# A change to a kernel

A Trainium2 kernel in raw Bass. Each change is traced through the code before it is run; then its result is given, and at the end why.

## The inputs

From the reference program:

~~~python
D_MODEL = 1024
BATCH = 1
SEQ = 256
DEPTH = 1
CONV_CH = 512
CONV_WIDTH = 31
N_HEADS = 8
N_KV_HEADS = 2
HEAD_DIM = 64
WINDOW = 128
ATTN_BLOCK = 128
N_GROUPS = 4
EXPERTS_PER_GROUP = 8
N_EXPERTS = N_GROUPS * EXPERTS_PER_GROUP
EXPERT_TOP_K = 2
D_FF_EXPERT = 512
MOE_BLOCK = 128
NORM_EPS = 1e-6
Q_DIM = N_HEADS * HEAD_DIM
KV_DIM = N_KV_HEADS * HEAD_DIM
IN_COLS = 2 * CONV_CH + Q_DIM + 2 * KV_DIM + 2 * D_MODEL
GRID_W = 64
CTX_LEN = 256
EPS = 1e-6
AXIS_ROPE_DIM = HEAD_DIM // 2
ROPE_THETA = 10000.0
Q_BLOCK = 128
HY_DIM = D_MODEL // 2
HY_ORDER = 2
HY_SHORT = 3
HY_EMB_BANDS = 16
HY_EMB_DIM = 1 + 2 * HY_EMB_BANDS
HY_FFN = 64
HY_FAST_DECAY = 0.3
HY_SLOW_DECAY = 1.5
HY_TARGET = 1e-2
Q_DIM_2 = N_HEADS * HEAD_DIM
KV_DIM_2 = N_KV_HEADS * HEAD_DIM
HY_COLS = (HY_ORDER + 1) * HY_DIM
GATE_COLS = 2 * D_MODEL
IN_COLS_2 = Q_DIM_2 + 2 * KV_DIM_2 + HY_COLS + GATE_COLS
PEER_HEADS = 8
PEER_N_KEYS = 128
PEER_N_EXPERTS = PEER_N_KEYS * PEER_N_KEYS
PEER_DK = 256
def setup_inputs(seed=0):
    out = dict(first_inputs(seed))
    for name, value in second_inputs(seed + 1).items():
        if name != "x":
            out[name + "_2"] = value
    return out
def setup_inputs(seed=0):
    import zlib
    import numpy as np
    out = dict(_drawn_inputs(seed))
    spreads = {}
    factors = {'g_mix': 2.696,
     'ln_conv_b': 3.033,
     'sinks': 3.08,
     'b_group': 4.952,
     'b_expert': 3.096,
     'norm_mix_g_2': 5.067,
     'norm_ffn_g_2': 23.96,
     'q_norm_g_2': 23.706,
     'k_norm_g_2': 27.862,
     'hy_conv_b_2': 4.854,
     'hf_b1_2': 5.451,
     'hf_b2_2': 5.047,
     'hf_b3_2': 3.728,
     'hf_freq_2': 8.0,
     'final_norm_g_2': 7.849,
     'b_dw': 3.029,
     'ln_conv_g': 4.182}
    for name, (base, spread) in spreads.items():
        noise = np.random.default_rng([zlib.crc32(name.encode()), seed]).standard_normal(out[name].shape)
        drawn = base * np.exp(spread * noise) if base else spread * noise
        out[name] = __import__('jax').numpy.asarray(drawn.astype(out[name].dtype))
    for name, factor in factors.items():
        out[name] = (out[name] * factor).astype(out[name].dtype)
    return out
~~~

## The kernel

This version passes the check below. Parts that the changes do not touch are left out, as marked.

~~~python
from contextlib import ExitStack
import numpy as np
import concourse.bass as bass
from concourse import mybir
P = 128
F32 = mybir.dt.float32
I32 = mybir.dt.int32
U32 = mybir.dt.uint32
ALU = mybir.AluOpType
ACT = mybir.ActivationFunctionType
AX = mybir.AxisListType
T = 256
NT = T // P
D = 1024
KD = D // P
CH = 512
KC = CH // P
TAPS = 31
HEADS, KV, HD = 8, 2, 64
EXPERTS, GROUPS, PER_GROUP = 32, 4, 8
FF = 512
CAP = 64
BLOCKS = T // CAP
EXTRA = 2 * T // CAP
SLOTS = 6
PIECE = 4096
STEPS = EXPERTS // 2
MAXSTEPS = (EXPERTS + EXTRA) // 2
ROWS = (EXPERTS + EXTRA) * CAP
PH, PKEYS, PTOP = 8, 128, 16
PICKS = PH * PTOP
ROWBUFS = 8
EPS = 1e-6
SLOPES = [2.0 ** (-8.0 * (h + 1) / HEADS) for h in range(HEADS)]
MASKED = 1.0e30
def shape_constants():
# ... lines 37 to 54 left out
    sign = np.tile(np.concatenate([-np.ones(16), np.ones(16)]), 2)
# ... lines 56 to 66 left out
    c["c_iota"] = np.tile(np.arange(EXPERTS, dtype=np.float32), (P, 1))
    return c
def build(nc, A, out):
    ctx = ExitStack()
    with ctx:
        def sb(name, shape, dt=F32):
            return ctx.enter_context(nc.sbuf_tensor(name, shape, dt))
        def sem(name):
            return ctx.enter_context(nc.semaphore(name))
        psum = ctx.enter_context(nc.psum_tensor("psum", [P, 8, 512], F32))
        ring = sb("ring", [P, SLOTS, PIECE])
        resid = sb("resid", [P, NT, D])
        scratch = sb("scratch", [P, NT, D])
        tok2 = sb("tok2", [P, NT, D])
        actT = sb("actT", [P, KD, T])
# ... lines 82 to 92 left out
        before = sb("before", [P, P])
# ... lines 94 to 108 left out
        epscol = sb("epscol", [P, 1])
# ... lines 110 to 158 left out
        Y = arena2[:, 2048:4096].rearrange("p (k c) -> p k c", c=CH)
# ... lines 160 to 162 left out
        pqT = arena2[:, :].rearrange("p (c t) -> p c t", t=T)
        keysT = spec[:, 0, :, :, :].rearrange("p a b c -> p (a b c)").rearrange("p (c n) -> p c n", n=P)
        cand = spec[:, 1, :, :, :].rearrange("p a b c -> p (a b c)")
        S = arena1[:, 0:4096].rearrange("p (t c n) -> p t c n", t=NT, n=P)
        qflat = qT[:, :, :].rearrange("p c t -> p (c t)")
        vflat = vtok[:, :, :].rearrange("p c t -> p (c t)")
        aflat = attnT[:, :, :].rearrange("p c t -> p (c t)")
        top_v = qflat[:, 0:512].rearrange("p (t c k) -> p t c k", t=NT, k=PTOP)
        top_i = qflat[:, 512:1024].bitcast(U32).rearrange("p (t c k) -> p t c k", t=NT, k=PTOP)
        top_f = kflat[:, 0:512].rearrange("p (t c k) -> p t c k", t=NT, k=PTOP)
        best = kflat[:, 512:768].rearrange("p (t h k) -> p t h k", t=NT, k=PTOP)
        where = kflat[:, 768:1024].bitcast(U32).rearrange("p (t n) -> p t n", t=NT)
        wi = vflat[:, 0:256].bitcast(U32).rearrange("p (t n) -> p t n", t=NT)
        wf = vflat[:, 256:512].rearrange("p (t n) -> p t n", t=NT)
        dots = aflat[:, 0:256].rearrange("p (t n) -> p t n", t=NT)
        gates = aflat[:, 256:512].rearrange("p (t n) -> p t n", t=NT)
        rowid = aflat[:, 512:768].bitcast(I32).rearrange("p (t n) -> p t n", t=NT)
        rowf = aflat[:, 768:1024].rearrange("p (t n) -> p t n", t=NT)
        rows = ring[:, 0:2, :].rearrange("p s (b d) -> p (s b) d", d=D)
        g2row, flrow = ring[:, 5, 0:D], ring[:, 5, D:2 * D]
        dotjunk = actT[:, 0:4, :].rearrange("p c t -> p (c t)")
        cur = sb("cur", [P, ROWBUFS], I32)
        dot8 = sb("dot8", [P, ROWBUFS])
        xs = nc.dram_tensor("moe_rows_in", (ROWS + P, D), F32, kind="Internal").ap()
        ys = nc.dram_tensor("moe_rows_out", (ROWS, D), F32, kind="Internal").ap()
        bank_full = [sem(f"bank_full{b}") for b in range(8)]
# ... lines 189 to 202 left out
        def ev(name):
            if name not in events:
                events[name] = sem(name)
            return events[name]
        def kpiece(w, c0, n=512):
            return w[:, c0:c0 + n].rearrange("(k p) n -> p k n", p=P)
        w_in, w_in2, ada = A["w_in"][0], A["w_in_2"][0], A["ada_w_2"][0]
# ... lines 210 to 226 left out
        pieces2 = [("q", kpiece(w_in2, 0)), ("kv", kpiece(w_in2, CH, 2 * KV * HD)),
                   ("hy0", kpiece(w_in2, h0)), ("hy1", kpiece(w_in2, h0 + CH)), ("hy2", kpiece(w_in2, h0 + 2 * CH)),
                   ("o0", A["w_attn_out_2"][0].rearrange("(k p) n -> p k n", p=P)),
                   ("g00", kpiece(w_in2, g2)), ("g01", kpiece(w_in2, g2 + 512)),
                   ("o1", A["w_hy_out_2"][0].rearrange("(k p) n -> p k n", p=P)),
                   ("g10", kpiece(w_in2, g2 + D)), ("g11", kpiece(w_in2, g2 + D + 512)),
                   ("m4", kpiece(ada, 2048)), ("m5", kpiece(ada, 2560)),
                   ("wo0", kpiece(A["w_out_2"][0], 0)), ("wo1", kpiece(A["w_out_2"][0], 512)),
                   ("keys", None),
                   ("pq0", kpiece(A["peer_wq_2"][0], 0)), ("pq1", kpiece(A["peer_wq_2"][0], 512)),
                   ("pq2", kpiece(A["peer_wq_2"][0], 1024)), ("pq3", kpiece(A["peer_wq_2"][0], 1536)),
                   ("m10", kpiece(ada, 5120)), ("m11", kpiece(ada, 5632))]
        place2 = {n: (i % SLOTS, i // SLOTS + 1) for i, (n, _) in enumerate(pieces2)}
        def view(slot, src):
            k, n = src.shape[1], src.shape[2]
            return ring[:, slot, 0:k * n].rearrange("p (k n) -> p k n", k=k)
        def pview(places, name, n=512):
            s = places[name][0]
            k = PIECE // n if n != 256 else KD
            return ring[:, s, 0:k * n].rearrange("p (k n) -> p k n", k=k)
        A_cols = dict(g_mix=0, b_dw=8, ln_g=12, ln_b=16, mixg=20, ffng2=28, g_ffn=36, hyw=44, hyb=80, skip=92)
        N_CONST, N_PRM = 3, 18
        ZEROED = ROWS // P + 1 + EXTRA * CAP // P
        stat_cols = {}
        def stat(name, n=NT):
            if name not in stat_cols:
                a = sum(w for _, w in stat_cols.values())
                assert a + n <= 400
                stat_cols[name] = (a, n)
            a, w = stat_cols[name]
            assert w == n
            return st[:, a:a + n]
        def rep_(ap, axis, shape):
            return ap.unsqueeze(axis).to_broadcast(shape)
        groups = {}
        def full(eng, name):
            b, n = groups[name]
            eng.wait_ge(bank_full[b], n)
            return psum[:, b, :]
        def emptied(eng, name):
            b, n = groups[name]
            eng.wait_ge(bank_read[b], n)
        block = ctx.enter_context(nc.Block())
        @block.tensor
        def _(pe):
            fills = [0] * 8
            order = [0]
            def bank(name):
                b = order[0] % 8
                order[0] += 1
                if fills[b]:
                    pe.wait_ge(bank_read[b], fills[b])
                fills[b] += 1
                groups[name] = (b, fills[b])
                return b
            def mm(o, lhsT, rhs, k, n):
                return nc.tensor.matmul(o, lhsT, rhs, start=(k == 0), stop=(k == n - 1))
            def to_T(name, rows, ev_name, n):
                pe.wait_ge(ev(ev_name), n)
                for g in range(4):
                    b = bank(f"{name}{g}")
                    for c in range(2):
                        for t in range(NT):
                            last = nc.tensor.transpose(psum[:, b, c * T + t * P:c * T + t * P + P],
                                                       rows[:, t, (2 * g + c) * P:(2 * g + c + 1) * P], ident[:, :])
                    last.then_inc(bank_full[b], 1)
            def proj_T(name, w, src, nk, chunks):
                for g in range(chunks // 2):
                    b = bank(f"{name}{g}")
                    for c in range(2):
                        m = (2 * g + c) * P
                        for k in range(nk):
                            last = mm(psum[:, b, c * T:(c + 1) * T], w[:, k, m:m + P], src[:, k, :], k, nk)
                    last.then_inc(bank_full[b], 1)
            def landed(places, name):
                s, n = places[name]
                pe.wait_ge((piece_in if places is place1 else piece2_in)[s], 16 * n)
# ... lines 304 to 389 left out
            def score(b, col, h, t, k0, k1):
                r = slice((h % 2) * HD, (h % 2) * HD + HD)
                return mm(psum[:, b, col:col + k1 - k0], qT[r, h // 2, t * P:(t + 1) * P], kdup[r, h // 4, k0:k1], 0, 1)
# ... lines 393 to 466 left out
            def out_proj(pl, tag):
                pe.wait_ge(ev(f"{tag}merged"), 1)
                for n in range(2):
                    landed(pl, f"wo{n}")
                    w = pview(pl, f"wo{n}")
                    for t in range(NT):
                        b = bank(f"{tag}x{t}{n}")
                        for k in range(KD):
                            last = mm(psum[:, b, :], mergedT[:, k, t * P:(t + 1) * P], w[:, k, :], k, KD)
                        last.then_inc(bank_full[b], 1)
# ... lines 477 to 500 left out
            def rows_T(h, n):
                pe.wait_ge(ev(f"rows_in{h}"), 16 * n)
                pe.sem_inc(pe_step, 1)
                for c in range(KD):
                    last = nc.tensor.transpose(psum[:, 0, c * CAP:(c + 1) * CAP], xrow[:, h, c * P:(c + 1) * P],
                                               ident[0:CAP, 0:CAP])
                last.then_inc(ev(f"rowsT_full{h}"), 1)
# ... lines 508 to 510 left out
                def up(h, j):
                    s = 3 * h + j
                    pe.wait_ge(piece_in[s], 16 * i + 16 * (base_use[s] + 1))
                    if j == 0:
                        pe.wait_ge(ev(f"rowsT_ready{h}"), i + 1)
                    w = ring[:, s, :].rearrange("p (k n) -> p k n", k=KD)
                    for k in range(KD):
                        last = mm(psum[0:CAP, 2 + 2 * h + j, :], xT[:, h, k, :], w[:, k, :], k, KD)
                    last.then_inc(ev(("gate_full", "up_full")[j] + str(h)), 1)
                def hid_T(h):
                    pe.wait_ge(ev(f"hid_ready{h}"), i + 1)
                    pe.sem_inc(pe_step, 1)
                    for k in range(4):
                        last = nc.tensor.transpose(psum[:, 1, (4 * h + k) * CAP:(4 * h + k + 1) * CAP],
                                                   hrow[:, h, k * P:(k + 1) * P], ident[0:CAP, 0:CAP])
                    last.then_inc(ev(f"hidT_full{h}"), 1)
                def down(h, n):
                    s = 3 * h + 2
                    if n == 0:
                        pe.wait_ge(piece_in[s], 16 * i + 16 * (base_use[s] + 1))
                        pe.wait_ge(ev(f"hidT_ready{h}"), i + 1)
                    w = ring[:, s, :].rearrange("p (k n) -> p k n", k=4)
                    pe.wait_ge(ev(f"down_read{n}"), 2 * i + h + 1)
                    for k in range(4):
                        last = mm(psum[0:CAP, 6 + n, :], hidT[:, h, k, :], w[:, k, n * 512:(n + 1) * 512], k, 4)
                    last.then_inc(ev(f"down_full{n}"), 1)
# ... lines 537 to 586 left out
            def score2(u):
                h, t = units[u]
                b = bank(f"sc{u}")
                score(b, 0, h, t, 0, 2 * T).then_inc(bank_full[b], 1)
            def pt2(u):
                pe.wait_ge(ev("p2_ready"), u + 1)
                b = bank(f"qt{u}")
                for kc in range(4):
                    last = nc.tensor.transpose(psum[:, b, kc * P:(kc + 1) * P], prob2[:, u % 8, kc * P:(kc + 1) * P], ident[:, :])
                last.then_inc(bank_full[b], 1)
            def pv2(u):
                h, t = units[u]
                emptied(pe, f"qt{u}")
                if u % 4 == 0:
                    bank(f"pw{h // 2}")
                b = groups[f"pw{h // 2}"][0]
                r = slice((h % 2) * HD, (h % 2) * HD + HD)
                for kc in range(4):
                    last = mm(psum[r, b, t * P:(t + 1) * P], vtok[:, kc, (h // 4) * HD:(h // 4 + 1) * HD],
                              pTbuf[:, u % 4, kc * P:(kc + 1) * P], kc, 4)
                if u % 4 == 3:
                    last.then_inc(bank_full[b], 1)
# ... lines 609 to 617 left out
            def rows_of(name, src, ready, n):
                pe.wait_ge(ev(ready), n)
                for t in range(NT):
                    b = bank(f"{name}{t}")
                    for c in range(KC):
                        last = nc.tensor.transpose(psum[:, b, c * P:(c + 1) * P], src[:, c, t * P:(t + 1) * P], ident[:, :])
                    last.then_inc(bank_full[b], 1)
# ... lines 625 to 642 left out
            merge(place2, "b", [(attnT, tuple(f"pw{i}" for i in range(4))), (hyoT, ())])
            def row_mod(tag, names):
                for j, nm in enumerate(names):
                    landed(place2, nm)
                    w = pview(place2, nm)
                    b = bank(f"{tag}{j}")
                    for k in range(KD):
                        last = mm(psum[:, b, :], scT[:, k, 0:1].to_broadcast([P, P]), w[:, k, :], k, KD)
                    last.then_inc(bank_full[b], 1)
            row_mod("G1", ("m4", "m5"))
            out_proj(place2, "b")
            pe.wait_ge(ev("keys1_in"), 16)
            landed(place2, "keys")
            kp = ring[:, place2["keys"][0], 0:2048].rearrange("p (c d) -> p c d", d=P)
            for g in range(4):
                b = bank(f"keyT{g}")
                for c in range(4):
                    last = nc.tensor.transpose(psum[:, b, c * P:(c + 1) * P], kp[:, 4 * g + c, :], ident[:, :])
                last.then_inc(bank_full[b], 1)
            to_T("pn", scratch, "pn_ready", 1)
            for g in range(4):
                emptied(pe, f"pn{g}")
            for j in range(4):
                landed(place2, f"pq{j}")
                proj_T(f"pq{j}", pview(place2, f"pq{j}"), actT, KD, 4)
            for t in range(NT):
                for n in range(2):
                    b = bank(f"xp{t}{n}")
                    for c in range(4):
                        last = nc.tensor.transpose(psum[:, b, c * P:(c + 1) * P], actT[:, 4 * n + c, t * P:(t + 1) * P], ident[:, :])
                    last.then_inc(bank_full[b], 1)
            for g in range(4):
                emptied(pe, f"keyT{g}")
            for j in range(4):
                for g in range(2):
                    emptied(pe, f"pq{j}{g}")
            for t in range(NT):
                for g in range(4):
                    b = bank(f"ks{t}{g}")
                    for i in range(4):
                        h, half = (4 * g + i) // 2, (4 * g + i) % 2
                        last = mm(psum[:, b, i * P:(i + 1) * P], pqT[:, 2 * h + half, t * P:(t + 1) * P],
                                  keysT[:, half * 8 + h, :], 0, 1)
                    last.then_inc(bank_full[b], 1)
            row_mod("G2", ("m10", "m11"))
        @block.sync
        def _(sp):
            sp.dma_start(ident[:, :], A["c_ident"]).then_inc(const_in, 16)
            rows_A = [("g_mix", 8), ("b_dw", 4), ("ln_conv_g", 4), ("ln_conv_b", 4), ("norm_mix_g_2", 8),
                      ("norm_ffn_g_2", 8), ("g_ffn", 8)]
            r = 0
            for nm, n in rows_A:
                sp.dma_start(prm[r:r + n, 0, :], A[nm][0].rearrange("(r c) -> r c", c=P)).then_inc(prm_in, 16)
                r += n
            sp.dma_start(prm[r:r + 36, 0, :], A["hy_conv_w_2"][0].rearrange("j (r c) -> (j r) c", c=P)).then_inc(prm_in, 16)
# ... lines 698 to 704 left out
            for i, nm in enumerate(("hf_b1_2", "hf_b2_2", "hf_b3_2", "hf_freq_2")):
                sp.dma_start(prmD[i:i + 1, :], A[nm]).then_inc(prm_in, 16)
            sp.dma_start(crow[0:8, :], A["c_2"][0].rearrange("(r c) -> r c", c=P)).then_inc(prm_in, 16)
            sp.dma_start(crow[8:16, :], A["c_ctx_2"].rearrange("(r c) -> r c", c=P)).then_inc(prm_in, 16)
# ... lines 709 to 713 left out
            last_reader = {"ada0": "mod0", "ada1": "mod0", "ada2": "mod1", "ada3": "mod1", "ada6": "mod2", "ada7": "mod2",
                           "ada8": "mod3", "ada9": "mod3", "ctxkv": "ckv1", "filt4": "h13", "wa": "wa1", "wg": "wg1",
                           "wq": "wq1", "wkv": "v1", "o0": "ao03", "g00": "ag01", "g01": "ag03", "o1": "ao13",
                           "g10": "ag11", "g11": "ag13", "wo0": "ax10", "wo1": "ax11"}
            def filled(name):
                b, n = groups[name]
                sp.wait_ge(bank_full[b], n)
            for i, (nm, src) in enumerate(pieces):
# ... lines 722 to 726 left out
                if i == 3:
# ... lines 728 to 731 left out
                    sp.dma_start(rope[:, :, :, :], A["c_rope"]).then_inc(ev("tables_in"), 16)
                    sp.dma_start(tok2[:, :, :], A["c_decay"].rearrange("p a m c -> p a (m c)")).then_inc(dec_in, 16)
                if nm == "filt4":
                    sp.wait_ge(ev("ctxn_ready"), 1)
                    sp.dma_start(resid[:, :, :], A["x"][0].rearrange("(t p) d -> p t d", p=P)).then_inc(x_in, 16)
            def expert_piece(s, e):
                h, j = s // 3, s % 3
                w = (A["w_gate"], A["w_up"], A["w_down"])[j][0]
                src = w[e, :, :] if isinstance(e, int) else w[bass.ds(e, 1), :, :].rearrange("e k n -> (e k) n")
                k = 4 if j == 2 else KD
                sp.dma_start(ring[:, s, :].rearrange("p (k n) -> p k n", k=k),
                             src.rearrange("(k p) n -> p k n", p=P)).then_inc(piece_in[s], 16)
# ... lines 744 to 747 left out
            def expert_step(i, experts):
                for s in range(SLOTS):
                    h = s // 3
                    if s % 3 < 2:
                        sp.wait_ge(ev(("gate_full", "up_full")[s % 3] + str(h)), i)
                    else:
                        sp.wait_ge(ev("down_full1"), 2 * i + h)
                    expert_piece(s, experts[h])
# ... lines 756 to 765 left out
            for i, (nm, src) in enumerate(pieces2):
# ... lines 767 to 774 left out
                if nm == "keys":
                    kp = ring[:, s, 0:2048].rearrange("p (a h d) -> p a h d", a=2, d=P)
                    for half, knm in enumerate(("peer_keys1_2", "peer_keys2_2")):
                        sp.dma_start(kp[:, half, :, :], A[knm][0].rearrange("h n d -> n h d")).then_inc(
                            (ev("keys1_in"), piece2_in[s])[half], 16)
                    continue
                sp.dma_start(view(s, src), src).then_inc(piece2_in[s], 16)
                if nm == "q":
                    sp.wait_ge(ev("amerged"), 1)
                    sp.dma_start(gfrow, A["g_final"].rearrange("(a n) -> a n", a=1).to_broadcast([P, D])).then_inc(ev("gf_in"), 16)
                if nm == "g11":
                    filled("pw3")
                    sp.dma_start(g1row, A["ada_b_2"][:, 2 * D:3 * D].to_broadcast([P, D])).then_inc(ev("g1_in"), 16)
                if nm == "m11":
                    filled("pq11")
                    sp.dma_start(g2row, A["ada_b_2"][:, 5 * D:6 * D].to_broadcast([P, D])).then_inc(ev("g2_in"), 16)
                    sp.dma_start(flrow, A["final_norm_g_2"].rearrange("(a n) -> a n", a=1).to_broadcast([P, D])).then_inc(ev("g2_in"), 16)
            for t in range(NT):
                sp.wait_ge(ev("final_ready"), t + 1)
                sp.dma_start(out[0, t * P:(t + 1) * P, :], resid[:, t, :]).then_inc(ev("out_sent"), 16)
            sp.wait_ge(ev("out_sent"), 16 * NT)
        @block.gpsimd
        def _(pool):
            steps = [0]
            def own(ins):
                steps[0] += 1
                ins.then_inc(pool_step, 1)
                pool.wait_ge(pool_step, steps[0])
            nc.gpsimd.memset(ones[:, :], 1.0).then_inc(const_in, 16)
            nc.gpsimd.memset(epscol[:, :], EPS).then_inc(const_in, 16)
            own(nc.gpsimd.memset(zeros, 0.0))
            for dst, nm in ((rbias[:, 0:GROUPS], "b_group"), (rbias[:, GROUPS:], "b_expert"), (sinkrow[:, :], "sinks"),
                            (qkg[:, 0, :], "q_norm_g_2"), (qkg[:, 1, :], "k_norm_g_2")):
                pool.dma_start(dst, A[nm].to_broadcast([P, A[nm].shape[1]])).then_inc(ev("rows_in"), 16)
            pool.dma_start(wroute[:, :, 0:GROUPS], A["w_group"][0].rearrange("(k p) n -> p k n", p=P)).then_inc(ev("rows_in"), 16)
            pool.dma_start(wroute[:, :, GROUPS:], A["w_expert"][0].rearrange("(k p) n -> p k n", p=P)).then_inc(ev("rows_in"), 16)
            for b in range(ROWS // P + 1):
                pool.dma_start(xs[b * P:(b + 1) * P, :], zeros).then_inc(ev("zeroed"), 16)
            for b in range(EXPERTS * CAP // P, ROWS // P):
                pool.dma_start(ys[b * P:(b + 1) * P, :], zeros).then_inc(ev("zeroed"), 16)
            pool.wait_ge(ev("trips_ready"), 1)
            n_iter = pool.value_load(trips[0:1, 0:1], min_val=STEPS, max_val=MAXSTEPS)
            pool.wait_ge(ev("zeroed"), 16 * ZEROED)
            pool.wait_ge(ev("rn_ready"), 1)
            for t in range(NT):
                for k in range(2):
                    pool.indirect_dma_start(out=xs[:, :], out_offset=bass.IndirectOffsetOnAxis(ap=sloti[:, 2 * t + k:2 * t + k + 1], axis=0),
                                            in_=scratch[:, t, :], in_offset=None).then_inc(ev("sent"), 16)
            pool.wait_ge(ev("sent"), 16 * 2 * NT)
            pool.dma_start(xrow[:, 0, :], xs[0:CAP, :]).then_inc(ev("rows_in0"), 16)
            with pool.Fori(0, n_iter) as i:
                pool.wait_ge(ev("rowsT_full1"), i + 1)
                pool.sem_inc(pool_step, 1)
                pool.dma_start(xrow[:, 1, :], xs[bass.ds((i * 2 + 1) * CAP, CAP), :]).then_inc(ev("rows_in1"), 16)
                pool.wait_ge(ev("rowsT_full0"), i + 1)
                pool.sem_inc(pool_step, 1)
                pool.dma_start(xrow[:, 0, :], xs[bass.ds((i * 2 + 2) * CAP, CAP), :]).then_inc(ev("rows_in0"), 16)
            pool.wait_ge(ev("stored0"), n_iter * 16 + 1)
            pool.sem_inc(pool_step, 1)
            pool.wait_ge(ev("stored1"), n_iter * 16 + 1)
            pool.sem_inc(pool_step, 1)
            for j in range(4):
                pool.indirect_dma_start(out=back[:, j, :], out_offset=None, in_=ys[:, :],
                                        in_offset=bass.IndirectOffsetOnAxis(ap=sloti[:, j:j + 1], axis=0)).then_inc(ev("fetched"), 16)
            filled_b, filled_n = groups["G21"]
            pool.wait_ge(bank_full[filled_b], filled_n)
            per = PICKS // ROWBUFS
            for r, tab in enumerate(("peer_u_2", "peer_v_2")):
                for t in range(NT):
                    if r == 0:
                        pool.wait_ge(ev("rowid_ready"), t + 1)
                    with pool.Fori(0, per) as i:
                        for b in range(ROWBUFS):
                            pool.wait_ge(ev("row_used"), (i + (2 * r + t) * per) * ROWBUFS + b + 1)
                            pool.sem_inc(pool_step, 1)
                            nc.gpsimd.tensor_copy(cur[:, b:b + 1], rowid[:, t, bass.ds(i * ROWBUFS + b, 1)]).then_inc(ev("cur_set"), 1)
                            pool.wait_ge(ev("cur_set"), (i + (2 * r + t) * per) * ROWBUFS + b + 1)
                            pool.sem_inc(pool_step, 1)
                            pool.indirect_dma_start(out=rows[:, b, :], out_offset=None, in_=A[tab][0],
                                                    in_offset=bass.IndirectOffsetOnAxis(ap=cur[:, b:b + 1], axis=0)).then_inc(ev(f"row_in{b}"), 16)
        @block.scalar
        def _(act):
            counts = {}
            def a(ins, name=None):
                s = ev(name) if name else act_step
                counts[s.name] = counts.get(s.name, 0) + 1
                ins.then_inc(s, 1)
                act.wait_ge(s, counts[s.name])
            def last(ins, name):
                b, n = groups[name]
                ins.then_inc(bank_read[b], 1)
                act.wait_ge(bank_read[b], n)
            def squares(tag, src):
                for t in range(NT):
                    a(nc.scalar.activation(scratch[:, t, :], src[:, t, :], ACT.Square, accum_out=stat(f"{tag}_ss")[:, t:t + 1]))
                a(nc.scalar.activation(stat(f"{tag}_sd"), stat(f"{tag}_ss"), ACT.Sqrt, bias=epscol[:, 0:1], scale=1.0 / D), f"{tag}_sd")
            def take_T(name, scale, bias=None):
                for g in range(4):
                    ps = full(act, f"{name}{g}")
                    for c in range(2):
                        k = 2 * g + c
                        kw = {} if bias is None else {"bias": bias[:, k:k + 1]}
                        ins = nc.scalar.activation(actT[:, k, :], ps[:, c * T:(c + 1) * T], ACT.Identity, scale=scale[:, k:k + 1], **kw)
                    last(ins, f"{name}{g}")
            def copy_out(name, dst, w=512, func=ACT.Copy, **kw):
                last(nc.scalar.activation(dst, full(act, name)[:, 0:w], func, **kw), name)
            act.wait_ge(const_in, 16 * N_CONST)
# ... lines 882 to 934 left out
            def gates_of(tag):
                for j in range(8):
                    br, i = j // 4, j % 4
                    if j >= 2:
                        emptied(act, f"{tag}o{(j - 2) // 4}{(j - 2) % 4}")
                    copy_out(f"{tag}g{br}{i}", sgate[:, j % 2, :], func=ACT.Sigmoid)
# ... lines 941 to 960 left out
                def hid_out(h):
                    act.wait_ge(ev(f"hidT_full{h}"), i + 1)
                    nc.scalar.activation(hidT[:, h, :, :].rearrange("p k c -> p (k c)"), psum[:, 1, h * 256:(h + 1) * 256],
                                         ACT.Copy).then_inc(ev(f"hidT_ready{h}"), 1)
                def down_out(h):
                    act.wait_ge(ev("down_full0"), 2 * i + h + 1)
                    act.wait_ge(ev(f"stored{h}"), 16 * i + 1)
                    nc.scalar.activation(yrow[:, h, 0:512], psum[0:CAP, 6, :], ACT.Copy).then_inc(ev("down_read0"), 1)
                def store(h):
                    act.wait_ge(ev("down_read0"), 2 * i + h + 2)
                    act.wait_ge(ev("down_read1"), 2 * i + h + 2)
                    act.dma_start(ys[bass.ds((i * 2 + h) * CAP, CAP), :], yrow[:, h, :]).then_inc(ev(f"stored{h}"), 16)
# ... lines 973 to 996 left out
            def exp_unit(u):
                act.wait_ge(ev("nmax"), u + 1)
                if u >= 8:
                    full(act, f"qt{u - 8}")
                else:
                    full(act, "kT")
                last(nc.scalar.activation(prob2[:, u % 8, :], full(act, f"sc{u}"), ACT.Exp, bias=stat("nm2", 16)[:, u:u + 1], scale=HD ** -0.5,
                                          accum_out=stat("sum2", 16)[:, u:u + 1]), f"sc{u}")
# ... lines 1005 to 1012 left out
            for o in range(2):
                for t in range(NT):
                    copy_out(f"vt{o}{t}", vtime[:, t, :])
                for part in range(2):
                    for f in range(NT):
                        copy_out(f"U{o}{part}{f}", Usb[:, 2 * part + f, :])
            act.wait_ge(ev("hy_ready"), 1)
            gates_of("b")
            for g in range(4):
                copy_out(f"keyT{g}", keysT[:, 4 * g:4 * g + 4, :].rearrange("p c n -> p (c n)"))
            act.wait_ge(ev("bh_ready"), 1)
            squares("pn", resid)
            take_T("pn", modsc[:, 2, :], mod[:, 24:32, 0])
            for j in range(4):
                for g in range(2):
                    k = 4 * j + 2 * g
                    copy_out(f"pq{j}{g}", pqT[:, k:k + 2, :].rearrange("p c t -> p (c t)"))
            for t in range(NT):
                for n in range(2):
                    copy_out(f"xp{t}{n}", tok2[:, t, n * 512:(n + 1) * 512])
            for t in range(NT):
                for g in range(4):
                    copy_out(f"ks{t}{g}", S[:, t, 4 * g:4 * g + 4, :].rearrange("p c n -> p (c n)"))
            for t in range(NT):
                act.wait_ge(ev("best_shift"), t + 1)
                a(nc.scalar.activation(gates[:, t, :], gates[:, t, :], ACT.Exp), "best_exp")
            for t in range(NT):
                act.wait_ge(ev("dots_ready"), t + 1)
                a(nc.scalar.activation(dots[:, t, :], dots[:, t, :], ACT.Gelu_apprx_tanh), "gelu_done")
            for t in range(NT):
                act.wait_ge(ev("x3_ready"), t + 1)
                a(nc.scalar.activation(tok2[:, t, :], resid[:, t, :], ACT.Square, accum_out=stat("ff_ss")[:, t:t + 1]))
                a(nc.scalar.activation(stat("ff_sd")[:, t:t + 1], stat("ff_ss")[:, t:t + 1], ACT.Sqrt, bias=epscol[:, 0:1], scale=1.0 / D), "ff_sd")
        @block.vector
        def _(dve):
            counts = {}
            V = nc.vector
            def v(ins, name=None):
                s = ev(name) if name else dve_step
                counts[s.name] = counts.get(s.name, 0) + 1
                ins.then_inc(s, 1)
                dve.wait_ge(s, counts[s.name])
            def last(ins, name):
                b, n = groups[name]
                ins.then_inc(bank_read[b], 1)
                dve.wait_ge(bank_read[b], n)
            def norm_rows(tag, src, name):
                dve.wait_ge(ev(f"{tag}_sd"), 1)
                v(V.reciprocal(stat(f"{tag}_r"), stat(f"{tag}_sd")))
                for t in range(NT):
                    v(V.tensor_scalar(scratch[:, t, :], src[:, t, :], stat(f"{tag}_r")[:, t:t + 1], None, ALU.mult),
                      name if t == NT - 1 else None)
# ... lines 1065 to 1073 left out
            MAGIC = 12582912.0
# ... lines 1075 to 1106 left out
            def keys_dup(name, c0, done=None):
                ps = full(dve, name)
                for g in range(KV):
                    for half in range(2):
                        ins = V.tensor_copy(kdup[half * HD:(half + 1) * HD, g, c0:c0 + T], ps[g * HD:(g + 1) * HD, 0:T])
                        if g == KV - 1 and half == 1:
                            last(ins, name)
                        else:
                            v(ins)
            keys_dup("ckT", T)
            v(V.tensor_copy(stat("dummy", 1), epscol[:, 0:1]), "ck_sq_done")
# ... lines 1118 to 1141 left out
            v(V.tensor_copy(stat("dummy", 1), epscol[:, 0:1]), "filters_ready")
# ... lines 1143 to 1161 left out
            v(V.tensor_copy(stat("dummy", 1), epscol[:, 0:1]), "k1_ready")
# ... lines 1163 to 1187 left out
            v(V.tensor_copy(stat("dummy", 1), epscol[:, 0:1]), "conv_ready")
# ... lines 1189 to 1197 left out
            def merge(tag):
                for j in range(8):
                    br, i = j // 4, j % 4
                    emptied(dve, f"{tag}g{br}{i}")
                    ps = full(dve, f"{tag}o{br}{i}")
                    dst = mergedT[:, 2 * i:2 * i + 2, :].rearrange("p c t -> p (c t)")
                    if br == 0:
                        last(V.tensor_tensor(dst, sgate[:, j % 2, :], ps, ALU.mult), f"{tag}o{br}{i}")
                    else:
                        last(V.tensor_tensor(mtmp[:, j % 2, :], sgate[:, j % 2, :], ps, ALU.mult), f"{tag}o{br}{i}")
                        v(V.tensor_tensor(dst, dst, mtmp[:, j % 2, :], ALU.add), f"{tag}merged" if i == 3 else None)
# ... lines 1209 to 1213 left out
            v(V.tensor_copy(stat("dummy", 1), epscol[:, 0:1]), "ah_ready")
# ... lines 1215 to 1308 left out
            def rows_out(h, n):
                dve.wait_ge(ev(f"rowsT_full{h}"), n)
                V.tensor_tensor(xT[:, h, :, :], psum[:, 0, :].rearrange("p (k c) -> p k c", k=KD),
                                rep_(colsA[:, 36:44], 2, [P, KD, CAP]), ALU.mult).then_inc(ev(f"rowsT_ready{h}"), 1)
            rows_out(0, 1)
            with dve.Fori(0, n_iter) as i:
# ... lines 1315 to 1373 left out
            v(V.tensor_copy(stat("dummy", 1), epscol[:, 0:1]), "short_ready")
            keys_dup("kT", 0)
            v(V.tensor_copy(stat("dummy", 1), epscol[:, 0:1]), "k2_ready")
            def unit_max(u):
                v(V.tensor_reduce(stat("m2", 16)[:, u:u + 1], full(dve, f"sc{u}"), AX.X, ALU.max))
                v(V.tensor_scalar(stat("nm2", 16)[:, u:u + 1], stat("m2", 16)[:, u:u + 1], -HD ** -0.5, None, ALU.mult), "nmax")
# ... lines 1380 to 1419 left out
                for t in range(NT):
                    r = resid[:, t, n * 512:(n + 1) * 512]
                    last(V.tensor_tensor(scratch[:, t, 0:512], g1row[:, n * 512:(n + 1) * 512], full(dve, f"bx{t}{n}"), ALU.mult), f"bx{t}{n}")
                    v(V.tensor_tensor(r, r, scratch[:, t, 0:512], ALU.add), "bh_ready" if n and t else None)
            norm_rows("pn", resid, "pn_ready")
            dve.wait_ge(ev("g2_in"), 32)
            def top16(vals, idx, src):
                for r in range(2):
                    a, b = vals[:, 8 * r:8 * r + 8], idx[:, 8 * r:8 * r + 8]
                    v(V.max(a, src))
                    v(V.max_index(b, a, src))
                    if r == 0:
                        v(V.match_replace(src, a, src, -3.0e38))
            for t in range(NT):
                for g in range(4):
                    emptied(dve, f"ks{t}{g}")
                for c in range(2 * PH):
                    top16(top_v[:, t, c, :], top_i[:, t, c, :], S[:, t, c, :])
                v(V.tensor_copy(top_f[:, t, :, :], top_i[:, t, :, :]))
                for h in range(PH):
                    c3 = cand[:, h * 256:(h + 1) * 256].rearrange("p (a b) -> p a b", a=PTOP)
                    v(V.tensor_tensor(c3, rep_(top_v[:, t, 2 * h, :], 2, [P, PTOP, PTOP]), rep_(top_v[:, t, 2 * h + 1, :], 1, [P, PTOP, PTOP]), ALU.add))
                    top16(best[:, t, h, :], where[:, t, h * PTOP:(h + 1) * PTOP], cand[:, h * 256:(h + 1) * 256])
                g3 = gates[:, t, :].rearrange("p (h k) -> p h k", k=PTOP)
                v(V.tensor_tensor(g3, best[:, t, :, :], best[:, t, :, 0:1].to_broadcast([P, PH, PTOP]), ALU.subtract), "best_shift")
                dve.wait_ge(ev("best_exp"), t + 1)
                v(V.tensor_reduce(stat("gsum", 8), g3, AX.X, ALU.add))
                v(V.reciprocal(stat("gsum", 8), stat("gsum", 8)))
                v(V.tensor_tensor(g3, g3, rep_(stat("gsum", 8), 2, [P, PH, PTOP]), ALU.mult))
                oh4 = cand.rearrange("p (h k a) -> p h k a", h=PH, k=PTOP)
                for half, (op, arg) in enumerate(((ALU.logical_shift_right, 4), (ALU.bitwise_and, 15))):
                    v(V.tensor_scalar(wi[:, t, :], where[:, t, :], arg, None, op))
                    v(V.tensor_copy(wf[:, t, :], wi[:, t, :]))
                    v(V.tensor_tensor(cand.rearrange("p (n a) -> p n a", a=PTOP), rep_(wf[:, t, :], 2, [P, PICKS, PTOP]),
                                      rep_(iota[:, 0:PTOP], 1, [P, PICKS, PTOP]), ALU.is_equal))
                    tf = top_f[:, t, :, :].rearrange("p (h s) k -> p h s k", s=2)[:, :, half, :]
                    v(V.tensor_tensor(oh4, oh4, rep_(tf, 2, [P, PH, PTOP, PTOP]), ALU.mult))
                    dst = rowf[:, t, :] if half == 0 else wf[:, t, :]
                    v(V.tensor_reduce(dst, cand.rearrange("p (n a) -> p n a", a=PTOP), AX.X, ALU.add))
                v(V.scalar_tensor_tensor(rowf[:, t, :], rowf[:, t, :], float(PKEYS), wf[:, t, :], ALU.mult, ALU.add))
                v(V.tensor_copy(rowid[:, t, :], rowf[:, t, :]), "rowid_ready")
            for j in range(2):
                r = g2row[:, j * 512:(j + 1) * 512]
                last(V.tensor_tensor(r, r, full(dve, f"G2{j}"), ALU.add), f"G2{j}")
            for t in range(NT):
                for n in range(2):
                    emptied(dve, f"xp{t}{n}")
            dve.sem_inc(ev("row_used"), ROWBUFS)
            per = PICKS // ROWBUFS
            for t in range(NT):
                with dve.Fori(0, per) as i:
                    for b in range(ROWBUFS):
                        dve.wait_ge(ev(f"row_in{b}"), (i + (t * per + 1)) * 16)
                        V.tensor_tensor_reduce(dotjunk, rows[:, b, :], tok2[:, t, :], 1.0, 0.0, ALU.mult, ALU.add,
                                               dot8[:, b:b + 1]).then_inc(ev("row_used"), 1)
                        dve.wait_ge(ev("row_used"), (i + t * per) * ROWBUFS + (ROWBUFS + b + 1))
                    V.tensor_copy(dots[:, t, bass.ds(i * ROWBUFS, ROWBUFS)], dot8[:, :]).then_inc(ev("dots_kept"), 1)
                    dve.wait_ge(ev("dots_kept"), i + (t * per + 1))
                v(V.tensor_copy(stat("dummy", 1), epscol[:, 0:1]), "dots_ready")
            for t in range(NT):
                dve.wait_ge(ev("gelu_done"), t + 1)
                v(V.tensor_tensor(gates[:, t, :], gates[:, t, :], dots[:, t, :], ALU.mult))
                v(V.memset(scratch[:, t, :], 0.0))
            for t in range(NT):
                with dve.Fori(0, per) as i:
                    for b in range(ROWBUFS):
                        dve.wait_ge(ev(f"row_in{b}"), (i + ((NT + t) * per + 1)) * 16)
                        V.scalar_tensor_tensor(scratch[:, t, :], rows[:, b, :], gates[:, t, bass.ds(i * ROWBUFS + b, 1)], scratch[:, t, :],
                                               ALU.mult, ALU.add).then_inc(ev("row_used"), 1)
                        dve.wait_ge(ev("row_used"), (i + (NT + t) * per) * ROWBUFS + (ROWBUFS + b + 1))
                v(V.tensor_tensor(scratch[:, t, :], scratch[:, t, :], g2row, ALU.mult))
                v(V.tensor_tensor(resid[:, t, :], resid[:, t, :], scratch[:, t, :], ALU.add), "x3_ready")
# ... lines 1492 to 1496 left out
_INS = ['x', 'g_mix', 'w_in', 'w_dw', 'b_dw', 'ln_conv_g', 'ln_conv_b', 'sinks', 'w_conv_out', 'w_attn_out', 'w_out', 'g_ffn',
# ... lines 1498 to 1502 left out
def kernel(**inputs):
# ... lines 1504 to 1511 left out
    for name, a in named.items():
        arrays[f"in_{name}_dram"] = a
        aps[name] = nc.dram_tensor(f"in_{name}_dram", a.shape, _mybir.dt.from_np(a.dtype), kind="ExternalInput").ap()
    out = nc.dram_tensor("out_0_dram", (1, T, D), F32, kind="ExternalOutput").ap()
# ... lines 1516 to 1519 left out
~~~

## The check

Each version is built for the chip and then run in the instruction-level simulator with its race detector on. The run must end, and the outputs must be finite and agree with the reference within bounds. A version can fail by a data race, a semaphore race, a deadlock, NaN or inf, wrong values, a read of memory that it has not written, or a refusal by the build. The simulator fills memory that was never written with NaN and refuses most reads of bytes that still belong to an earlier tile.

## Change 1, to the kernel above

~~~diff
--- before.py
+++ after.py
@@ -179,7 +179,7 @@
         rowid = aflat[:, 512:768].bitcast(I32).rearrange("p (t n) -> p t n", t=NT)
         rowf = aflat[:, 768:1024].rearrange("p (t n) -> p t n", t=NT)
         rows = ring[:, 0:2, :].rearrange("p s (b d) -> p (s b) d", d=D)
-        g2row, flrow = ring[:, 5, 0:D], ring[:, 5, D:2 * D]
+        g2row, flrow = ring[:, 4, 0:D], ring[:, 4, D:2 * D]
         dotjunk = actT[:, 0:4, :].rearrange("p c t -> p (c t)")
         cur = sb("cur", [P, ROWBUFS], I32)
         dot8 = sb("dot8", [P, ROWBUFS])
@@ -232,10 +232,9 @@
                    ("g10", kpiece(w_in2, g2 + D)), ("g11", kpiece(w_in2, g2 + D + 512)),
                    ("m4", kpiece(ada, 2048)), ("m5", kpiece(ada, 2560)),
                    ("wo0", kpiece(A["w_out_2"][0], 0)), ("wo1", kpiece(A["w_out_2"][0], 512)),
-                   ("keys", None),
+                   ("keys", None), ("m10", kpiece(ada, 5120)), ("m11", kpiece(ada, 5632)),
                    ("pq0", kpiece(A["peer_wq_2"][0], 0)), ("pq1", kpiece(A["peer_wq_2"][0], 512)),
-                   ("pq2", kpiece(A["peer_wq_2"][0], 1024)), ("pq3", kpiece(A["peer_wq_2"][0], 1536)),
-                   ("m10", kpiece(ada, 5120)), ("m11", kpiece(ada, 5632))]
+                   ("pq2", kpiece(A["peer_wq_2"][0], 1024)), ("pq3", kpiece(A["peer_wq_2"][0], 1536))]
         place2 = {n: (i % SLOTS, i // SLOTS + 1) for i, (n, _) in enumerate(pieces2)}
         def view(slot, src):
             k, n = src.shape[1], src.shape[2]
@@ -659,32 +658,34 @@
                 for c in range(4):
                     last = nc.tensor.transpose(psum[:, b, c * P:(c + 1) * P], kp[:, 4 * g + c, :], ident[:, :])
                 last.then_inc(bank_full[b], 1)
+            row_mod("G2", ("m10", "m11"))
             to_T("pn", scratch, "pn_ready", 1)
             for g in range(4):
                 emptied(pe, f"pn{g}")
-            for j in range(4):
-                landed(place2, f"pq{j}")
-                proj_T(f"pq{j}", pview(place2, f"pq{j}"), actT, KD, 4)
+                emptied(pe, f"keyT{g}")
             for t in range(NT):
                 for n in range(2):
                     b = bank(f"xp{t}{n}")
                     for c in range(4):
                         last = nc.tensor.transpose(psum[:, b, c * P:(c + 1) * P], actT[:, 4 * n + c, t * P:(t + 1) * P], ident[:, :])
                     last.then_inc(bank_full[b], 1)
+            def key_scores(t, g):
+                for pair in range(2):
+                    emptied(pe, f"pq{g}{pair}")
+                b = bank(f"ks{t}{g}")
+                for i in range(4):
+                    h, half = (4 * g + i) // 2, (4 * g + i) % 2
+                    last = mm(psum[:, b, i * P:(i + 1) * P], pqT[:, 2 * h + half, t * P:(t + 1) * P],
+                              keysT[:, half * 8 + h, :], 0, 1)
+                last.then_inc(bank_full[b], 1)
+            for j in range(4):
+                landed(place2, f"pq{j}")
+                proj_T(f"pq{j}", pview(place2, f"pq{j}"), actT, KD, 4)
+                if j:
+                    key_scores(0, j - 1)
+            key_scores(0, 3)
             for g in range(4):
-                emptied(pe, f"keyT{g}")
-            for j in range(4):
-                for g in range(2):
-                    emptied(pe, f"pq{j}{g}")
-            for t in range(NT):
-                for g in range(4):
-                    b = bank(f"ks{t}{g}")
-                    for i in range(4):
-                        h, half = (4 * g + i) // 2, (4 * g + i) % 2
-                        last = mm(psum[:, b, i * P:(i + 1) * P], pqT[:, 2 * h + half, t * P:(t + 1) * P],
-                                  keysT[:, half * 8 + h, :], 0, 1)
-                    last.then_inc(bank_full[b], 1)
-            row_mod("G2", ("m10", "m11"))
+                key_scores(1, g)
         @block.sync
         def _(sp):
             sp.dma_start(ident[:, :], A["c_ident"]).then_inc(const_in, 16)
@@ -785,8 +786,8 @@
                 if nm == "g11":
                     filled("pw3")
                     sp.dma_start(g1row, A["ada_b_2"][:, 2 * D:3 * D].to_broadcast([P, D])).then_inc(ev("g1_in"), 16)
-                if nm == "m11":
-                    filled("pq11")
+                if nm == "pq3":
+                    filled("G20")
                     sp.dma_start(g2row, A["ada_b_2"][:, 5 * D:6 * D].to_broadcast([P, D])).then_inc(ev("g2_in"), 16)
                     sp.dma_start(flrow, A["final_norm_g_2"].rearrange("(a n) -> a n", a=1).to_broadcast([P, D])).then_inc(ev("g2_in"), 16)
             for t in range(NT):
@@ -836,7 +837,7 @@
             for j in range(4):
                 pool.indirect_dma_start(out=back[:, j, :], out_offset=None, in_=ys[:, :],
                                         in_offset=bass.IndirectOffsetOnAxis(ap=sloti[:, j:j + 1], axis=0)).then_inc(ev("fetched"), 16)
-            filled_b, filled_n = groups["G21"]
+            filled_b, filled_n = groups["pq31"]
             pool.wait_ge(bank_full[filled_b], filled_n)
             per = PICKS // ROWBUFS
             for r, tab in enumerate(("peer_u_2", "peer_v_2")):
@@ -1023,16 +1024,20 @@
             act.wait_ge(ev("bh_ready"), 1)
             squares("pn", resid)
             take_T("pn", modsc[:, 2, :], mod[:, 24:32, 0])
+            for t in range(NT):
+                for n in range(2):
+                    copy_out(f"xp{t}{n}", tok2[:, t, n * 512:(n + 1) * 512])
+            def scores_out(t, g):
+                copy_out(f"ks{t}{g}", S[:, t, 4 * g:4 * g + 4, :].rearrange("p c n -> p (c n)"))
             for j in range(4):
                 for g in range(2):
                     k = 4 * j + 2 * g
                     copy_out(f"pq{j}{g}", pqT[:, k:k + 2, :].rearrange("p c t -> p (c t)"))
-            for t in range(NT):
-                for n in range(2):
-                    copy_out(f"xp{t}{n}", tok2[:, t, n * 512:(n + 1) * 512])
-            for t in range(NT):
-                for g in range(4):
-                    copy_out(f"ks{t}{g}", S[:, t, 4 * g:4 * g + 4, :].rearrange("p c n -> p (c n)"))
+                if j:
+                    scores_out(0, j - 1)
+            scores_out(0, 3)
+            for g in range(4):
+                scores_out(1, g)
             for t in range(NT):
                 act.wait_ge(ev("best_shift"), t + 1)
                 a(nc.scalar.activation(gates[:, t, :], gates[:, t, :], ACT.Exp), "best_exp")
@@ -1423,6 +1428,9 @@
                     v(V.tensor_tensor(r, r, scratch[:, t, 0:512], ALU.add), "bh_ready" if n and t else None)
             norm_rows("pn", resid, "pn_ready")
             dve.wait_ge(ev("g2_in"), 32)
+            for j in range(2):
+                r = g2row[:, j * 512:(j + 1) * 512]
+                last(V.tensor_tensor(r, r, full(dve, f"G2{j}"), ALU.add), f"G2{j}")
             def top16(vals, idx, src):
                 for r in range(2):
                     a, b = vals[:, 8 * r:8 * r + 8], idx[:, 8 * r:8 * r + 8]
@@ -1430,16 +1438,16 @@
                     v(V.max_index(b, a, src))
                     if r == 0:
                         v(V.match_replace(src, a, src, -3.0e38))
-            for t in range(NT):
-                for g in range(4):
-                    emptied(dve, f"ks{t}{g}")
-                for c in range(2 * PH):
+            def best_of(t, h):
+                if h % 2 == 0:
+                    emptied(dve, f"ks{t}{h // 2}")
+                for c in (2 * h, 2 * h + 1):
                     top16(top_v[:, t, c, :], top_i[:, t, c, :], S[:, t, c, :])
+                c3 = cand[:, h * 256:(h + 1) * 256].rearrange("p (a b) -> p a b", a=PTOP)
+                v(V.tensor_tensor(c3, rep_(top_v[:, t, 2 * h, :], 2, [P, PTOP, PTOP]), rep_(top_v[:, t, 2 * h + 1, :], 1, [P, PTOP, PTOP]), ALU.add))
+                top16(best[:, t, h, :], where[:, t, h * PTOP:(h + 1) * PTOP], cand[:, h * 256:(h + 1) * 256])
+            def rows_of_table(t):
                 v(V.tensor_copy(top_f[:, t, :, :], top_i[:, t, :, :]))
-                for h in range(PH):
-                    c3 = cand[:, h * 256:(h + 1) * 256].rearrange("p (a b) -> p a b", a=PTOP)
-                    v(V.tensor_tensor(c3, rep_(top_v[:, t, 2 * h, :], 2, [P, PTOP, PTOP]), rep_(top_v[:, t, 2 * h + 1, :], 1, [P, PTOP, PTOP]), ALU.add))
-                    top16(best[:, t, h, :], where[:, t, h * PTOP:(h + 1) * PTOP], cand[:, h * 256:(h + 1) * 256])
                 g3 = gates[:, t, :].rearrange("p (h k) -> p h k", k=PTOP)
                 v(V.tensor_tensor(g3, best[:, t, :, :], best[:, t, :, 0:1].to_broadcast([P, PH, PTOP]), ALU.subtract), "best_shift")
                 dve.wait_ge(ev("best_exp"), t + 1)
@@ -1458,16 +1466,9 @@
                     v(V.tensor_reduce(dst, cand.rearrange("p (n a) -> p n a", a=PTOP), AX.X, ALU.add))
                 v(V.scalar_tensor_tensor(rowf[:, t, :], rowf[:, t, :], float(PKEYS), wf[:, t, :], ALU.mult, ALU.add))
                 v(V.tensor_copy(rowid[:, t, :], rowf[:, t, :]), "rowid_ready")
-            for j in range(2):
-                r = g2row[:, j * 512:(j + 1) * 512]
-                last(V.tensor_tensor(r, r, full(dve, f"G2{j}"), ALU.add), f"G2{j}")
-            for t in range(NT):
-                for n in range(2):
-                    emptied(dve, f"xp{t}{n}")
-            dve.sem_inc(ev("row_used"), ROWBUFS)
             per = PICKS // ROWBUFS
-            for t in range(NT):
-                with dve.Fori(0, per) as i:
+            def row_dots(t, i0, i1):
+                with dve.Fori(i0, i1) as i:
                     for b in range(ROWBUFS):
                         dve.wait_ge(ev(f"row_in{b}"), (i + (t * per + 1)) * 16)
                         V.tensor_tensor_reduce(dotjunk, rows[:, b, :], tok2[:, t, :], 1.0, 0.0, ALU.mult, ALU.add,
@@ -1475,7 +1476,21 @@
                         dve.wait_ge(ev("row_used"), (i + t * per) * ROWBUFS + (ROWBUFS + b + 1))
                     V.tensor_copy(dots[:, t, bass.ds(i * ROWBUFS, ROWBUFS)], dot8[:, :]).then_inc(ev("dots_kept"), 1)
                     dve.wait_ge(ev("dots_kept"), i + (t * per + 1))
-                v(V.tensor_copy(stat("dummy", 1), epscol[:, 0:1]), "dots_ready")
+            for h in range(PH):
+                best_of(0, h)
+            dve.sem_inc(ev("row_used"), ROWBUFS)
+            rows_of_table(0)
+            for t in range(NT):
+                for n in range(2):
+                    emptied(dve, f"xp{t}{n}")
+            for h in range(PH):
+                best_of(1, h)
+                row_dots(0, h * per // (PH + 1), (h + 1) * per // (PH + 1))
+            rows_of_table(1)
+            row_dots(0, PH * per // (PH + 1), per)
+            v(V.tensor_copy(stat("dummy", 1), epscol[:, 0:1]), "dots_ready")
+            row_dots(1, 0, per)
+            v(V.tensor_copy(stat("dummy", 1), epscol[:, 0:1]), "dots_ready")
             for t in range(NT):
                 dve.wait_ge(ev("gelu_done"), t + 1)
                 v(V.tensor_tensor(gates[:, t, :], gates[:, t, :], dots[:, t, :], ALU.mult))
~~~

### Trace

1. The hunks in order.
 - `g2row, flrow` move from ring slot 5 to slot 4.
 - `pieces2`: m10 and m11 move ahead of pq0..pq3.
 - PE: `row_mod("G2", ...)` moves before `to_T("pn")`; the xp transposes move before pq; `key_scores` interleaves with the projections.
 - Sync: the bias loads now follow pq3 and `filled("G20")`.
 - Pool: its gate becomes `groups["pq31"]`.
 - ACT: xp copies come first, then pq and ks copies interleaved.
 - DVE: the G2 add moves up; `best_of`, `rows_of_table` and `row_dots` are split; the `row_used` credit comes earlier.

2. Ring slots, by index modulo 6. The old list gave pq0..pq3 indices 16..19 (slots 4, 5, 0, 1) and m10, m11 indices 20, 21 (slots 2, 3). The new list gives m10 16 (slot 4), m11 17 (slot 5), pq0 18 (slot 0), pq1 19 (slot 1), pq2 20 (slot 2), pq3 21 (slot 3). Previous tenants are g11, m4, m5, wo0, wo1, keys, the same sequence by position. `landed` waits `16 * n` with n = i // 6 + 1: m10 and m11 need 3, and pq0..pq3 need 4. Slot 3's third load is keys, whose second half increments `piece2_in[3]` by 16, so pq3's 64 counts correctly. The waits on the previous reader are in left-out lines 767 to 774; the predecessor at each position is unchanged.

3. Do `g2row` and `flrow` overwrite a live piece? Slot 4 holds m10. Its only reader is G20, and `filled("G20")` waits for that group's last matmul, which the Trainium skill's TensorE page says completes in program order. No later piece goes into slot 4, since the list ends at slot 3. The two loads write columns 0:1024 and 1024:2048, and `rows` covers slots 0 and 1 only. DVE's `wait_ge(ev("g2_in"), 32)` precedes its in-place add, and 32 is the full sum of both loads.

4. Can sync stall before those loads? m10 needs g11 read, m11 needs G10, pq0 needs G11, pq1 and pq2 need the `bx` products, and pq3 needs keyT. All are PE work ahead of G2 in program order. G20 itself needs only m10 and a free bank. That chain does not depend on `g2_in`.

5. Banks, numbering G10 as 0 for convenience: G10 0, G11 1, bx 2..5, keyT 6, 7, 0, 1, G20 2, G21 3, pn 4, 5, 6, 7, xp 0, 1, 2, 3, pq00 4, pq01 5, pq10 6, pq11 7, ks00 0, pq20 1, pq21 2, ks01 3, pq30 4, pq31 5, ks02 6, ks03 7, ks10..ks13 0..3.
 - G20 waits for bx00, which DVE reads independently of G2.
 - pn2 and pn3 wait for keyT0 and keyT1, which ACT copies before `bh_ready`.
 - xp10 waits for G20 to be read. DVE does that after `norm_rows("pn")` and `g2_in`; neither needs xp.
 - pq00 waits for pn0, which PE has already awaited through `emptied`.
 - ks00 waits for xp00, copied by ACT right after `take_T`.

6. Does the ACT order match PE's? ACT reads pn0..3, xp00..11, pq00, pq01, pq10, pq11, ks00, pq20, pq21, ks01, pq30, pq31, ks02, ks03, ks10..13. PE produces exactly that order. Each `last` waits `bank_read[b]` for the n that `groups` recorded, and each bank's readers follow its fills. At j=1 PE issues pq10 and pq11, then `key_scores(0, 0)` waits for pq00 and pq01 copies; ACT does these without needing ks00. At j=3, ks02 reuses bank 6, last held by pq10, already copied. There is no cycle.

7. Operands of `key_scores(t, g)`: chunk `2 * h + half` is 4g+i. ACT's pq copies for j write chunks 4j..4j+3, in pairs, so the two `emptied` waits on pq{g}0 and pq{g}1 cover all four. For t=1 the same waits are already met. keysT is covered by `emptied(pe, f"keyT{g}")`, now beside the pn waits. Each score has its own start flag and disjoint columns, and nothing accumulates across them.

8. Earlier writes. tok2 is filled before pqT instead of after, still past ACT's wait on `bh_ready` and the pn norm. S in arena1 is written while PE still projects; PE then reads actT, ring, pqT (arena2) and keysT (spec), none of which is arena1. DVE's `match_replace` alters S[:, 0, c] while ACT writes S[:, 1]; the halves are disjoint. `best_of(t, h)` uses c = 2h, 2h+1 and waits ks{t}{h//2} at even h, which covers c = 4g..4g+3.

9. `dotjunk` aliases actT[:, 0:4], read by xp and pq matmuls. The first `row_dots` follows `best_of(1, 0)`, which waits for ks10 to be emptied, after all pq and xp on PE. That dependency closes the overlap.

10. Is the pool gate strong enough? Gathers write slots 0 and 1, holding pq0 and pq1. `bank_full` for pq31 is reached only after pq3's matmuls, so both pieces have been read. g2row is outside those slots, so the G21 wait is not needed.

11. `row_used`: the credit of 8 now arrives before `rows_of_table(0)`, and the sequencer may post it early. The pool first waits `rowid_ready` ≥ 1, and its slots are protected by pq31, so an early credit exposes nothing. All increments are still DVE's.

12. Loop bounds, per = 16: h*16//9 gives 0, 1, 3, 5, 7, 8, 10, 12, 14, then 16. The pieces are 0..1, 1..3, ... 12..14, 14..16, with no gap and none empty. At i=0, b=0 the DVE wait is 9 = 8 + 1. At i=7, b=0 it is 65 = 8 + 56 + 1. At i=15, b=7 it is 136 = 8 + 128. `row_in` waits (i+1)*16 and `dots_kept` waits i+1, both continuous across pieces. For t=1 the offsets add 16 trips. `v` is never inside a loop, so its Python counts hold.

13. Could pool and DVE block each other? While DVE runs `best_of(1, h)`, pool waits for credits at most 8 rows ahead; `row_dots` later returns them. `rows_of_table(1)` waits `best_exp` 2: ACT runs both exps before its first `dots_ready` wait, so it answers. `rowid_ready` 2 then precedes pool's t=1 pass. Table r=1 needs no new rowid.

14. Shared DVE temporaries: cand is rewritten by `best_of(1, h)` only after `rows_of_table(0)` finished with it; where, top_v, top_i, gates and rowid are sliced by t. Pool's copies read rowid[:, 0] while DVE writes rowid[:, 1] and rowf[:, 1], different bytes. dot8 is rewritten only after the `dots_kept` wait. tok2 is covered by the `emptied` waits on xp before the first dots.

15. Weighing: slot order, banks, credits and loop counts all agree. The riskiest new access is `dotjunk` writing actT while PE may project, closed by the ks10 wait in `best_of(1, 0)`; next is g2row over m10, closed by `filled("G20")`. What remains open is only the left-out slot waits. The forecast is a pass.

Verdict before the run: it passes the check (chance of passing: 88 in 100).

### Result

The version passed the check.

## Why change 1 passed

A near version deadlocked:

~~~text
DeadlockException: Deadlock detected!
simulate(): machine quiescent with 34 timeline(s) still parked — deadlock:
  core 0 I-2103: parked on SemWait { wait: SyncWait { sync_type: semaphore, id: 110, ant_name: Some("bank_read2"), wait_mode: sem_ge_imm, wait_value: Some(25), wait_reg: None }, receive_overhead_ns: 29 }
  core 0 I-2466: parked on SemWait { wait: SyncWait { sync_type: semaphore, id: 188, ant_name: Some("final_ready"), wait_mode: sem_ge_imm, wait_value: Some(1), wait_reg: None }, receive_overhead_ns: 0 }
[cut]
~~~

From that version to this one:

~~~diff
--- before.py
+++ after.py
@@ -1025,14 +1025,18 @@
             squares("pn", resid)
             take_T("pn", modsc[:, 2, :], mod[:, 24:32, 0])
+            for t in range(NT):
+                for n in range(2):
+                    copy_out(f"xp{t}{n}", tok2[:, t, n * 512:(n + 1) * 512])
+            def scores_out(t, g):
+                copy_out(f"ks{t}{g}", S[:, t, 4 * g:4 * g + 4, :].rearrange("p c n -> p (c n)"))
             for j in range(4):
                 for g in range(2):
                     k = 4 * j + 2 * g
                     copy_out(f"pq{j}{g}", pqT[:, k:k + 2, :].rearrange("p c t -> p (c t)"))
-            for t in range(NT):
-                for n in range(2):
-                    copy_out(f"xp{t}{n}", tok2[:, t, n * 512:(n + 1) * 512])
-            for t in range(NT):
-                for g in range(4):
-                    copy_out(f"ks{t}{g}", S[:, t, 4 * g:4 * g + 4, :].rearrange("p c n -> p (c n)"))
+                if j:
+                    scores_out(0, j - 1)
+            scores_out(0, 3)
+            for g in range(4):
+                scores_out(1, g)
             for t in range(NT):
                 act.wait_ge(ev("best_shift"), t + 1)
~~~

The change makes the tensor queue issue pn, xp, pq00, pq01, pq10, pq11, ks00, pq20 and so on, over eight banks taken in turn. The code's rule: `bank` waits `pe.wait_ge(bank_read[b], fills[b])` for the previous fill to be copied out. Counting twelve fills from xp00, ks00 is the ninth, so it reuses xp00's bank and needs `copy_out(f"xp{t}{n}", ...)` for xp00 done first. In this version that copy follows `take_T("pn", ...)` directly, ahead of every pq copy, and each `scores_out` stands where the matching `key_scores` stands.

The near version kept the scalar order: all pq, then xp, then ks. There the scalar queue copies pq11 and waits for pq20 to be full. The tensor queue issues pq20 only after ks00, and ks00 waits for xp00's copy. Each waits on the other for ever.

The message fits: I-2103 is parked on `bank_read2` at 25, likely ks00's wait for xp00's bank, though it prints no engine for it and the rest is cut. I-2466, parked on `final_ready`, is the output store left downstream. The lines that differ between the two versions are exactly this scalar order.

On a chip. No chip run of this version is shown, and a pass in the simulator leaves that open.

The trace in hindsight. The forecast was right. Steps 5 and 6 decided it: ks00 falls on xp00's bank, and the scalar order "pq10, pq11, ks00, pq20" equals the tensor order. Recounted, slots, banks, piece bounds 0, 1, 3, 5, 7, 8, 10, 12, 14, 16 and waits 9, 65, 136 hold. Step 2's slot-reuse waits rest on left-out lines; step 8 on left-out earlier uses of the arena. The pass settles both for the simulator only, along with the early credit in step 11 and the earlier reuse of slot 4 in step 3.

To carry over. When a change reorders the fills of a rotating set of PSUM banks, list the producer's fills and each reader's copies side by side, and check that the fill eight places back is copied before the reader waits on anything issued after the reuse.
